# A change to a kernel

A Trainium2 kernel in raw Bass. Each change is traced through the code before it is run; then its result is given, and at the end why.

## The inputs

From the reference program:

~~~python
D_MODEL = 1024
BATCH = 1
SEQ = 256
DEPTH = 1
HEAD_DIM = 64
N_SWA_HEADS = 8
N_SWA_KV = 2
WINDOW = 128
BLOCK = 128
N_DSA_HEADS = 4
N_IDX_HEADS = 4
IDX_DIM = 64
TOPK_MAX = 256
N_MEM_HEADS = 4
MEM_LEN = 256
N_BRANCH = 3
D_FF = 4 * D_MODEL
ROPE_THETA = 10000.0
EPS = 1e-6
SWA_WIDTH = N_SWA_HEADS * HEAD_DIM
SWA_KV_WIDTH = N_SWA_KV * HEAD_DIM
DSA_WIDTH = N_DSA_HEADS * HEAD_DIM
MEM_WIDTH = N_MEM_HEADS * HEAD_DIM
IN_SPLITS = (SWA_WIDTH, SWA_KV_WIDTH, SWA_KV_WIDTH,
             DSA_WIDTH, HEAD_DIM, HEAD_DIM,
             N_IDX_HEADS * IDX_DIM, IDX_DIM, N_IDX_HEADS,
             MEM_WIDTH, N_BRANCH * D_MODEL)
D_IN = sum(IN_SPLITS)
DEPTH_2 = 2
N_A_LAYERS = DEPTH_2 // 2
N_B_LAYERS = DEPTH_2 - N_A_LAYERS
DN_ALPHA = (2.0 * DEPTH_2) ** 0.25
DN_BETA = (8.0 * DEPTH_2) ** -0.25
LN_EPS = 1e-5
FFN_DIM = int(math.ceil(8 * D_MODEL / 3 / 256)) * 256
SGU_HIDDEN = 4 * D_MODEL
SGU_HALF = SGU_HIDDEN // 2
SGU_GROUPS = 8
SGU_CHUNK = 128
N_HEADS = 16
def setup_inputs(seed=0):
    out = dict(first_inputs(seed))
    for name, value in second_inputs(seed + 1).items():
        if name != "x":
            out[name + "_2"] = value
    return out
def setup_inputs(seed=0):
    import zlib
    import numpy as np
    out = dict(_drawn_inputs(seed))
    spreads = {}
    factors = {'g_mix': 3.291,
     'b_gate': 8.0,
     'sinks': 23.624,
     'g_mem': 8.0,
     'g_mlp': 3.131,
     'g_final': 2.758,
     'rel_table_2': 4.062,
     'sgu_ln_g_2': 8.0,
     'sgu_ln_b_2': 51.02,
     'sgu_b_s_2': 4.737,
     'cmp_b1_2': 22.891}
    for name, (base, spread) in spreads.items():
        noise = np.random.default_rng([zlib.crc32(name.encode()), seed]).standard_normal(out[name].shape)
        drawn = base * np.exp(spread * noise) if base else spread * noise
        out[name] = jnp.asarray(drawn.astype(out[name].dtype))
    for name, factor in factors.items():
        out[name] = (out[name] * factor).astype(out[name].dtype)
    return out
~~~

## The kernel

This version passes the check below. Parts that the changes do not touch are left out, as marked.

~~~python
from contextlib import ExitStack
import numpy as np
import concourse.bass as bass
from concourse import mybir
F32 = mybir.dt.float32
I32 = mybir.dt.int32
BF16 = mybir.dt.bfloat16
F32R = mybir.dt.float32r
ACT = mybir.ActivationFunctionType
ALU = mybir.AluOpType
AX = mybir.AxisListType
P = 128
S = 256
NB = S // P
D = 1024
KT = D // P
HD = 64
UNIT = 2048
UC = UNIT // KT
# ... lines 20 to 27 stand in the diff
GONE = -3e38
RMS_EPS, LN_EPS = 1e-6, 1e-5
ALPHA = (2.0 * 2) ** 0.25
C_QS, C_KS, C_VS, C_QD, C_KD, C_VD, C_QI, C_KI, C_WI, C_QM, C_GATE = (
    0, 512, 640, 768, 1024, 1088, 1152, 1408, 1472, 1476, 1732)
N_PROJ = -(-C_GATE // UC)
N_IDX = 4
TOPK = min(256, S // 4)
T_QS, T_KS, T_QD, T_KD, T_QI, T_KI, T_QM, N_TURN = 0, 4, 5, 7, 8, 10, 11, 13
R_COLS = T_QM * P
MLP_CHUNKS = 4 * D // UC
FFN = 2816
FFN_CHUNKS = FFN // UC
# ... lines 41 to 46 left out
NH, NG = 16, 4
N_CMP = S // 16 - 1
CMP_KEYS = [sum(16 * n + 31 <= (b + 1) * P - 1 for n in range(N_CMP)) for b in range(NB)]
# ... lines 50 to 56 stand in the diff
TOK = {0: 3, 1: 5, 3: 8}
def plan_units():
    u = [("proj", i) for i in range(N_PROJ)] + [("memkv", i) for i in range(2)]
# ... lines 60 to 91 left out
def plan_tiles():
    names = []
    def norm(n):
        return [("n", n, b, h) for b in range(NB) for h in range(2)]
    def half_norm(n, b):
        return [("n", n, b, h) for h in range(2)]
# ... lines 98 to 100 left out
    def mix(steps):
        out = []
        for s in steps:
            if s[0] == "G":
                out += [("g", 2 * s[1] + s[2])]
# ... lines 106 to 113 stand in the diff
    names += mix(MIX1)
    names += [("mw", j) for j in range(KT // 2)] + [("mg", ft) for ft in range(KT)]
    names += norm(2)
# ... lines 117 to 137 left out
    held, out, turn = [0] * 8, {}, 0
    for seq, name in enumerate(names):
# ... lines 140 to 155 left out
        else:
            bank, turn = turn % 4, turn + 1
# ... lines 158 to 160 left out
UNITS = {name: i for i, name in enumerate(plan_units())}
SPLITS = dict(UNITS)
SPLIT_NAMES = list(SPLITS)
ORDER = plan_units()
GATES = 12
# ... lines 166 to 172 stand in the diff
        if name not in SPLITS:
            continue
# ... lines 175 to 196 left out
def split_free(name):
    q = SPLITS[name]
    held = [n for n in ORDER if n in SPLITS and SPLITS[n] < q and split_slot(SPLITS[n]) == split_slot(q)]
    return UNITS[held[-1]] + 1 if held else 0
def width(name):
    return KT * (3 * NH if name == ("qg", 0) else UC)
def arrival(u):
    held = [ORDER[j][0] for j in range(u % SLOTS, u + 1, SLOTS)]
    return 16 * (len(held) + held.count("pdm"))
TILES = plan_tiles()
ACC_DONE = {2: ("wout", 3), 3: ("md", MLP_CHUNKS - 1), 4: ("w2", 0, FFN_CHUNKS - 1), 5: ("so", 7),
            6: ("w2", 1, FFN_CHUNKS - 1), 7: ("w2", 2, FFN_CHUNKS - 1), 8: ("wo", 3),
            9: ("w2", 3, FFN_CHUNKS - 1)}
ACC_NORM = {name: n for n, name in ACC_DONE.items()}
# ... lines 211 to 229 left out
def two_blocks(nc, t, out):
    ctx = ExitStack()
    with ctx:
        def sb(name, shape, dt=F32):
            return ctx.enter_context(nc.sbuf_tensor(name, shape, dt))
        def place(offset):
# ... lines 236 to 239 left out
        def sem(name):
            return ctx.enter_context(nc.semaphore(name))
        banks = [ctx.enter_context(nc.psum_tensor(f"bank{i}", [P, 512], F32)) for i in range(8)]
        acc = banks[4:8]
# ... lines 244 to 246 left out
        ring = sb("ring", [P, SLOTS, UNIT])
        resid = sb("resid", [P, NB, D])
        xn = sb("xn", [P, NB, D])
        hT_hi = sb("hT_hi", [P, KT, S], F32R)
        hT_lo = sb("hT_lo", [P, KT, S], F32R)
        act_out = sb("act_out", [P, 4, 512])
        gain_rows = sb("gain_rows", [P, 2, D])
        gain_bc, bias_bc = gain_rows[:, 0, :], gain_rows[:, 1, :]
        place(128)
        with nc.sbuf_tensor("shared_rows", [P, 3 * MLP_BODY * 512], F32) as shared_rows:
# ... lines 257 to 262 left out
        with nc.sbuf_tensor("arena", [P, ARENA], F32) as arena:
            pass
        two = sb("two", [P, 2, KT, S], F32R)
# ... lines 266 to 269 left out
        const = sb("const", [P, N_CONST])
        zeros = sb("zeros", [P, S])
        ones = sb("ones", [1, P])
        colv = sb("colv", [P, N_COLV])
# ... lines 274 to 276 left out
        stats = sb("stats", [P, NB, 4, 6])
        mv = sb("mv", [P, NB, 2])
        msq = sb("msq", [P, NB])
        sd = sb("sd", [P, NB])
        rstd = sb("rstd", [P, NB])
# ... lines 282 to 292 left out
        pos_i = sb("pos_i", [P, NB], I32)
        pos_f = sb("pos_f", [P, NB])
# ... lines 295 to 301 stand in the diff
            at[0] += n
            if len(shape) == 1:
                return a
            names = "abcd"[:len(shape)]
            return a.rearrange("p (%s) -> p %s" % (" ".join(names), " ".join(names)),
                               **{x: s for x, s in zip(names[:-1], shape[:-1])})
# ... lines 308 to 311 left out
        at = [0]
        memt = take(at, NB, D, of=shared_rows)
# ... lines 314 to 319 stand in the diff
        pc = take(at, NB, NH, 32, of=shared_rows)
        pcT = take(at, NG, S, of=shared_rows)
        at = [2 * KT * S]
# ... lines 323 to 326 left out
        at = [2 * KT * S]
        proj = take(at, NB, C_GATE)
# ... lines 329 to 338 left out
        both_hT = (hT_hi, hT_lo)
        both_two = (two[:, 0], two[:, 1])
        at = [0]
# ... lines 342 to 348 left out
        at = [0]
# ... lines 350 to 366 left out
        rel_dram = nc.dram_tensor("rel_scratch", (NH, P, N_REL), F32, kind="Internal")
# ... lines 368 to 371 left out
        row_valid = const[:, K_ROW:K_ROW + 1]
        arrived = [sem(f"arrived{i}") for i in range(SLOTS)]
        half_done = sem("half_done")
# ... lines 375 to 384 stand in the diff
        gb_in = sem("gb_in")
        sgu_in = sem("sgu_in")
# ... lines 387 to 390 left out
        cols_ready = sem("cols_ready")
        var_ready, sd_ready, xn_ready = sem("var_ready"), sem("sd_ready"), sem("xn_ready")
        ht_rounded = sem("ht_rounded")
        angle_ready, trig_ready = sem("angle_ready"), sem("trig_ready")
# ... lines 395 to 416 left out
        def tile_ready(eng, name):
            eng.wait_ge(tile_done, TILES[name][2] + 1)
            return bank_of(name)
        def tile_copied(eng, name):
            eng.wait_ge(tile_read[TILES[name][0]], TILES[name][1] + 1)
        def frees(name):
            return tile_read[TILES[name][0]]
        def two_streams(cols):
            return cols.rearrange("p (t c) -> p c t", t=2)
# ... lines 426 to 435 left out
        def halves(q, n):
            place = split_slot(q)
            if place == EXTRA:
                return [r.rearrange("p k s -> p (k s)")[:, 0:n] for r in both_two]
            at = split_shift(q)
            return [split[:, place, part, at:at + n] for part in range(2)]
        def parts(name, k):
            return [r.rearrange("p (k c) -> p k c", k=k) for r in halves(SPLITS[name], width(name))]
        def chained(eng, step):
            count = [0]
            def link(ins):
                ins.then_inc(step, 1)
                count[0] += 1
                eng.wait_ge(step, count[0])
# ... lines 450 to 493 left out
        def pair_bank(i, p):
            return acc[(4 * i + p) % 3]
# ... lines 496 to 503 stand in the diff
                return w.rearrange("(r k p) c -> r p k c", p=P, k=2)[r]
            w_in = t["w_in"][0]
# ... lines 506 to 510 left out
            def source(name):
# ... lines 512 to 531 left out
            def load(name):
                u = UNITS[name]
                if u >= SLOTS:
                    sp.wait_ge(split_ready, AHEAD + SPLITS[ORDER[u - SLOTS]] + 1)
                if name[0] == "pdm":
                    for j, w in enumerate((t["w_proj_dsa"][0], t["w_proj_mem"][0])):
                        sp.dma_start(ring[:, u % SLOTS, j * D:(j + 1) * D].rearrange("p (k c) -> p k c", k=2),
                                     w.rearrange("(k p) c -> p k c", p=P)[:, :, name[1] * 512:(name[1] + 1) * 512]
                                     ).then_inc(arrived[u % SLOTS], 16)
                    return
                src = source(name)
                n = src.shape[1] * src.shape[2]
                dst = ring[:, u % SLOTS, 0:n].rearrange("p (k c) -> p k c", k=src.shape[1])
                sp.dma_start(dst, src).then_inc(arrived[u % SLOTS], 16)
# ... lines 546 to 548 left out
            def load_loop(first, turns, sources, between=None):
# ... lines 550 to 555 left out
                with sp.Fori(1, turns) as i:
                    for k, src in enumerate(sources):
                        s = (u + k) % SLOTS
                        view = src(i)
                        dst = ring[:, s, :].rearrange("p (k c) -> p k c", k=view.shape[1])
                        split = sp.snap(i * BODY + (AHEAD + q + k - SLOTS + 1))
                        sp.wait_ge(split_ready, split)
                        sp.dma_start(dst, view).then_inc(arrived[s], 16)
            def column(w, c):
                return lambda i: w[:, :, bass.ds(sp.snap(i * (c[0] * UC) + c[1] * UC), UC)]
            def rows(w, c):
                return lambda i: w[bass.ds(sp.snap(i * c[0] + c[1]), 1)].rearrange("r p k c -> (r p) k c")
            def second_cmp():
                sp.wait_ge(cmp_used, 1)
                load_cmp(1, 0)
                sp.wait_ge(tile_done, TILES[("cr", 0)][2] + 1)
                load_cmp(1, 1)
            def ffn(f):
# ... lines 574 to 576 left out
                for k in range(FFN_BODY):
                    body += [column(w1[f], (FFN_BODY, k + 1)), column(w3[f], (FFN_BODY, k + 1)),
                             rows(w2[f], (FFN_BODY, k))]
                load_loop(("w1", f, 1), (FFN_CHUNKS - 1) // FFN_BODY, body, second_cmp if f == 2 else None)
                load(("w2", f, FFN_CHUNKS - 1))
# ... lines 582 to 592 stand in the diff
            some("memkv", 2)
            some("gate", 12)
# ... lines 595 to 610 left out
            sp.wait_ge(unit_used, UNITS[("w2", 1, FFN_CHUNKS - 1)] + 1)
# ... lines 612 to 620 left out
            for b in range(NB):
                for h in range(2):
                    sp.wait_ge(xn_ready, 4 * 9 + 2 * b + h + 1)
                    sp.dma_start(out[0, b * P:(b + 1) * P, h * 512:(h + 1) * 512],
                                 resid[:, b, h * 512:(h + 1) * 512]).then_inc(stored, 16)
            sp.wait_ge(stored, 16 * 4)
        @block.tensor
        def _(pe):
            owed = [0]
            def mm(o, lhsT, rhs, start, stop):
                ins = pe.matmul(o, lhsT, rhs, start=start, stop=stop)
                return ins
            def settle(ins):
                if owed[0]:
                    ins.then_inc(unit_used, owed[0])
                    owed[0] = 0
            def open_tile(name):
                b, held, _ = TILES[name]
                if held:
                    pe.wait_ge(tile_read[b], held)
                return banks[b]
            def have(name):
                if name in SPLITS:
                    pe.wait_ge(split_ready, AHEAD + SPLITS[name] + 1)
                else:
                    u = UNITS[name]
                    pe.wait_ge(arrived[u % SLOTS], arrival(u))
            def turn(o, a, n=P):
                return pe.transpose(o, a, ident[0:n, 0:n])
            def passes(k, last):
                return ((0, 0, k == 0, False), (0, 1, False, False), (1, 0, False, k == last))
            def up_T_split(o, unit, c0, n, norm=None, act=both_hT):
                for k in range(KT):
                    if norm is not None:
                        normed(norm, NB - 1, k)
                    for w, a, start, stop in passes(k, KT - 1):
                        ins = mm(o, unit[w][:, k, c0:c0 + n], two_streams(act[a][:, k, :]), start, stop)
# ... lines 658 to 669 stand in the diff
                        ins = mm(o, act[a][:, k, b * P:(b + 1) * P], two_streams(unit[w][:, k, 0:n]), start,
                                 stop)
                        if start:
                            settle(ins)
                return ins
# ... lines 675 to 693 left out
            def down_last(before, last, n):
                units = [before]
                def add(u, b, h, ks=range(2)):
                    unit, act = units[u]
# ... lines 698 to 706 left out
                add(1, 0, 0).then_inc(half_done, 1)
                add(1, 0, 1).then_inc(half_done, 1)
                add(0, 1, 0)
                add(1, 1, 0).then_inc(half_done, 1)
                add(0, 1, 1).then_inc(unit_used, 1)
                for h in range(2):
                    if n < 9:
                        turn_rows(n, 0, h)
# ... lines 715 to 721 stand in the diff
                    ins = turn(o[:, k * P:(k + 1) * P], rows[:, b, (h * 4 + k) * P:(h * 4 + k + 1) * P])
                    if k == 0:
                        settle(ins)
                ins.then_inc(tile_done, 1)
# ... lines 726 to 729 left out
            def down_all(kind, n):
                def unit(i):
# ... lines 732 to 735 left out
                for i in range(2):
                    down_split(*unit(i), opens=i == 0)
                down_last(unit(2), lambda: unit(3), n)
# ... lines 739 to 782 stand in the diff
                up_T_split(o[:, 0:S], parts(("memkv", 0), KT), f * P, P, None if f else 1, both_two).then_inc(tile_done, 1)
            owed[0] += 1
            have(("memkv", 1))
            for b in range(NB):
                o = open_tile(("mv", b))
                up_tok_split(o[:, 0:S], parts(("memkv", 1), KT), S, b, None, both_two).then_inc(tile_done, 1)
            owed[0] += 1
            def gate(i, f):
                have(("gate", i))
                o = open_tile(("g", 2 * i + f))
                up_T_split(o[:, 0:S], parts(("gate", i), KT), f * P, P).then_inc(tile_done, 1)
# ... lines 794 to 796 left out
            for i in range(-(-N_TURN // 2)):
                o = open_tile(("turn", i))
                for j in range(2 * i, min(2 * i + 2, N_TURN)):
                    for b in range(NB):
                        src = roped[:, b, j * P:(j + 1) * P] if j < T_QM else \
# ... lines 802 to 807 left out
                tile_copied(pe, ("turn", i))
            tile_copied(pe, ("mk", 1))
            tile_copied(pe, ("mv", 1))
# ... lines 811 to 816 left out
                tiles = [open_pair(("I", 2 * half + a)) for a in range(2)]
# ... lines 818 to 1301 left out
            unit, rows = wo(1)
# ... lines 1303 to 1305 left out
            down_half(unit, rows, 1).then_inc(unit_used, 1)
            pair_values(N_PAIR - 1)
            down_last(wo(2), lambda: wo(3), 8)
            ffn(3)
# ... lines 1310 to 1324 stand in the diff
                free = split_free(name) if i is None else i * BODY + (u - SPLIT + 1)
                act.wait_ge(arrived[u % SLOTS], (0 if i is None else i * (16 * BODY // SLOTS)) + arrival(u))
                if i is not None or free:
                    act.wait_ge(unit_used, free)
                if name == ("wout", 3):
                    act.wait_ge(unit_used, UNITS[("pdm", 1)] + 1)
                elif name == ("so", 7):
                    act.wait_ge(hid_ready, MLP_CHUNKS + FFN_CHUNKS + 8)
                act.activation(halves(q if i is None else q + BODY, n)[0], ring[:, u % SLOTS, 0:n],
                               ACT.Copy).then_inc(hi_ready, 1)
            def round_next(name, k):
                round_unit(ORDER[UNITS[name] + k])
            def deviation(n, b):
                act.wait_ge(var_ready, NB * n + b + 1)
# ... lines 1339 to 1378 stand in the diff
                deviation(n, 0)
                round_turned(n, 0)
                if between:
                    round_unit(between)
                deviation(n, 1)
                if after:
                    after()
                round_turned(n, 1)
            def copy_tile(name, dst, cols=S):
                o = tile_ready(act, name)
                act.activation(dst, o[:, 0:cols], ACT.Copy).then_inc(frees(name), 1)
            def copy_streams(name, dst, cols=S, scale=1.0):
                o = tile_ready(act, name)
                act.activation(in_order(dst), from_streams(o[:, 0:cols]), ACT.Copy, scale=scale).then_inc(frees(name), 1)
# ... lines 1393 to 1417 stand in the diff
            for b in range(NB):
                copy_streams(("mv", b), vm[:, b, :])
            round_unit(("gate", 2))
            def gate(i, f):
                f += 2 * i
                o = tile_ready(act, ("g", f))
# ... lines 1424 to 1429 stand in the diff
                copy_tile(("turn", i), qkT[:, 2 * i:2 * i + n, :].rearrange("p a s -> p (a s)"), n * S)
            gate(0, 1)
# ... lines 1432 to 1441 left out
            def copy_probs(n):
                tiles = attention(n)
                for p in range(4):
# ... lines 1445 to 1448 left out
                    dst = probT[:, (4 * n + p) % 4].rearrange("p a k q -> p a (k q)")[:, :, 0:w]
                    src = o[:, :].rearrange("p (a s) -> p a s", a=2)[:, :, 0:w]
                    act.activation(dst, src, ACT.Copy).then_inc(frees(("T", n, p)), 1)
            def copy_out(n):
                act.wait_ge(pv_done, 4 * n + 4)
                dst, src = out_place(n, 0)
                act.activation(dst, src, ACT.Copy).then_inc(o_rounded, 1)
# ... lines 1456 to 1728 left out
        def _(dve):
            link = chained(dve, dve_step)
            dve.sem_inc(split_ready, AHEAD)
            def angles():
                dve.wait_ge(const_in, 16)
# ... lines 1734 to 1751 left out
                dve.tensor_scalar(ang[:, 3], ang[:, 1], -1.0, float(np.pi / 2), ALU.mult, ALU.add).then_inc(angle_ready, 1)
            def low_unit(name, i=None, offset=0):
                u, q = UNITS[name] + offset, SPLITS[name] + offset
                dve.wait_ge(hi_ready, (0 if i is None else i * BODY) + (q + 1))
                if i is None and ORDER[u - 1] in BY_POOL:
                    dve.wait_ge(split_ready, AHEAD + q)
                n = width(name)
                hi, lo = halves(q if i is None else q + BODY, n)
# ... lines 1760 to 1809 stand in the diff
                else:
                    dve.wait_ge(half_done, 3 * (n - 2) + 2 * b + h + 1)
                r = resid[:, b, h * 512:(h + 1) * 512].rearrange("p (t c) -> p t c", t=2)
# ... lines 1813 to 1816 left out
            def add(n, b, h):
                add_rows(n, b, h)
                add_stats(b, h)
            def finish(n, b):
# ... lines 1821 to 1825 left out
                ins.then_inc(var_ready, 1)
                if b == 0:
                    dve.wait_ge(gb_in, gain_loads(n))
                dst = xn if n == 2 else resid
                for h in range(2):
                    cols = slice(h * 512, (h + 1) * 512)
# ... lines 1832 to 1834 left out
                    else:
                        if h == 0:
                            dve.wait_ge(var_ready, NB * n + b + 1)
                        link(dve.scalar_tensor_tensor(out=d, in0=r, scalar=mv[:, b, 0:1], in1=gain_bc[:, cols],
                                                      op0=ALU.subtract, op1=ALU.mult))
                    if h == 0:
                        dve.wait_ge(sd_ready, NB * n + b + 1)
# ... lines 1842 to 1847 left out
                    ins.then_inc(xn_ready, 1)
            def low_turned(n, b, h):
                name = ("n", n, b, h)
# ... lines 1851 to 1858 stand in the diff
                finish(n, 0)
                add_rows(n, 1, 0)
                if n < 9:
                    low_turned(n, 0, 0)
                add_stats(1, 0)
                if n < 9:
                    low_turned(n, 0, 1)
                add(n, 1, 1)
                finish(n, 1)
# ... lines 1868 to 1891 stand in the diff
                v = proj[:, :, c0:c0 + nh * HD].rearrange("p b (h e) -> p b h e", e=HD)
                x1, x2 = v[:, :, :, 0:32], v[:, :, :, 32:64]
                sin, cos = (trig[:, i].unsqueeze(2).to_broadcast([P, NB, nh, 32]) for i in range(2))
# ... lines 1895 to 2382 left out
        def _(pool):
            link = chained(pool, pool_step)
            def low_unit(name):
                q, u = SPLITS[name], UNITS[name]
                hi, lo = halves(q, UNIT)
                pool.wait_ge(hi_ready, q + 1)
                pool.wait_ge(split_ready, AHEAD + q)
                pool.tensor_tensor(lo, ring[:, u % SLOTS, :], hi.bitcast(F32), ALU.subtract).then_inc(split_ready, 1)
# ... lines 2391 to 2394 left out
            def load_rows(n):
                if n > 2:
                    pool.wait_ge(xn_ready, 4 * n)
                if n < 4:
                    row = t["g_mlp"][0] if n == 2 else t["g_final"]
                    pool.dma_start(gain_bc, row.partition_broadcast(P)).then_inc(gb_in, 16)
                else:
                    l, j = (n - 4) // 3, (n - 4) % 3
                    pool.dma_start(gain_bc, t["ln_g_2"][l, j].partition_broadcast(P)).then_inc(gb_in, 16)
                    pool.dma_start(bias_bc, t["ln_b_2"][l, j].partition_broadcast(P)).then_inc(gb_in, 16)
# ... lines 2405 to 2410 stand in the diff
            for ft in range(KT):
                pool.wait_ge(gated_parts, ft + 1)
                link(pool.tensor_tensor(gate_tile(ft), gate_tile(ft), gate_tile(8 + ft), ALU.add))
                pool.tensor_tensor(gate_tile(ft), gate_tile(ft), gate_tile(16 + ft), ALU.add).then_inc(merged_raw, 1)
# ... lines 2415 to 2422 left out
            rows = rel_dram.ap().rearrange("h (r i) n -> (h r) i n", r=P // NH)
# ... lines 2424 to 2439 left out
            pool.dma_start(sgu_g, t["sgu_ln_g_2"][0].partition_broadcast(P)).then_inc(sgu_in, 16)
            chunk_of_first(6)
            pool.dma_start(sgu_b, t["sgu_ln_b_2"][0].partition_broadcast(P)).then_inc(sgu_in, 16)
# ... lines 2443 to 2474 left out
    consts = np.zeros((P, N_CONST), np.float32)
# ... lines 2476 to 2495 left out
    consts, onehot = shape_constants()
# ... lines 2497 to 2505 left out
~~~

## The check

Each version is built for the chip and then run in the instruction-level simulator with its race detector on. The run must end, and the outputs must be finite and agree with the reference within bounds. A version can fail by a data race, a semaphore race, a deadlock, NaN or inf, wrong values, a read of memory that it has not written, or a refusal by the build. The simulator fills memory that was never written with NaN and refuses most reads of bytes that still belong to an earlier tile.

## Change 1, to the kernel above

~~~diff
--- before.py
+++ after.py
@@ -20,8 +20,9 @@
 SLOTS = 3
 SPLIT = 3
 AHEAD = SLOTS - 1
-WARM_FIRST = 6
-WARM_START = 12
+WARM_START = 9
+WARM_TURN = 3
+WARM_FIRST = 4
 PROBS = 4
 BODY = 6
 NEG = -1e30
@@ -50,7 +51,7 @@
 N_REL = 2 * P + P - 1
 N_FFN = 4
 MLP_BODY, FFN_BODY = 3, 2
-V_GMIX, V_GMEM, V_GMLP, V_GFIN, V_LNG, V_LNB, V_BG, N_VEC = 0, 1, 2, 3, 4, 10, 16, 19
+V_BG, N_VEC = 0, 3
 V_B1, V_PE, N_COLV = KT * N_VEC, KT * N_VEC + 4, KT * N_VEC + 4 + 32
 K_ID, K_SWA, K_CAUSAL, K_FREQ, K_ROW, N_CONST = 0, 128, 384, 640, 672, 673
 KV_ORDER = (3, 5, 0, 1, 2, 4)
@@ -106,8 +107,9 @@
             elif s[0] == "T":
                 out += [("T", s[1], p) for p in range(4)]
         return out
-    names += half_norm(0, 0) + [("vec",)] + half_norm(0, 1)
-    names += [("p", i, b) for i in range(5) for b in range(NB)] + norm(1)
+    names += half_norm(0, 0) + [("p", 0, 0)] + half_norm(0, 1) + [("p", 1, 0), ("p", 0, 1), ("p", 1, 1)]
+    names += [("p", i, b) for i in range(2, 4) for b in range(NB)]
+    names += half_norm(1, 0) + [("p", 4, 0)] + half_norm(1, 1) + [("p", 4, 1), ("vec",)]
     names += [("p", i, b) for i in range(5, N_PROJ) for b in range(NB)]
     names += [("mk", f) for f in range(2)] + [("mv", b) for b in range(NB)]
     names += [("g", 0)] + [("turn", i) for i in range(-(-N_TURN // 2))] + [("g", 1)]
@@ -166,7 +168,7 @@
 EXTRA = SPLIT
 LAST = {("wout", 3), ("md", MLP_CHUNKS - 1), ("so", 7), ("wo", 3)} | {("w2", f, FFN_CHUNKS - 1) for f in range(N_FFN)}
 SECOND = {("w3", 0, 0), ("sv", 1), ("w3", 1, 0), ("kv", 5), ("q", 0), ("w3", 3, 0)}
-BY_POOL = SECOND | {("pdm", 1)}
+BY_POOL = SECOND | {("pdm", 1), ("proj", 0)}
 def plan_split_slots():
     slots, turn = [], 0
     for name in ORDER:
@@ -295,7 +297,6 @@
         trig = sb("trig", [P, 2, NB, 32])
         ang = sb("ang", [P, 4, NB, 32])
         probT = act_out[:].rearrange("p a (x k q) -> p a x k q", x=2, k=2)
-        hT_tmp = act_out[:].rearrange("p a (x s) -> p (a x) s", x=2)
         def take(at, *shape, of=None):
             n = int(np.prod(shape))
             a = (arena if of is None else of)[:, at[0]:at[0] + n]
@@ -314,6 +315,7 @@
         vec_rows = take(at, D, of=shared_rows)[0:N_VEC]
         pe_rows = take(at, P, of=shared_rows)[0:32]
         b1_rows = take(at, P, of=shared_rows)[0:4]
+        g_mix_row = take(at, D, of=shared_rows)[0:1]
         roped = take([0], NB, R_COLS, of=shared_rows)
         rel = [xn_flat.rearrange("p (h s) -> p h s", s=S), take([0], NH // 2, S, of=shared_rows)]
         at = [NH // 2 * S]
@@ -375,10 +377,12 @@
         unit_used = sem("unit_used")
         hi_ready = sem("hi_ready")
         split_ready = sem("split_ready")
-        hT_rounded, hT_ready = sem("hT_rounded"), sem("hT_ready")
+        hT_rounded = sem("hT_rounded")
+        first_in, first_hi, first_lo = sem("first_in"), sem("first_hi"), sem("first_lo")
+        g_mix_in, g_mix_ready, g_mem_in = sem("g_mix_in"), sem("g_mix_ready"), sem("g_mem_in")
         tile_done = sem("tile_done")
         tile_read = [sem(f"tile_read{i}") for i in range(8)]
-        x_in = [sem(f"x_in{b}") for b in range(NB)]
+        x_in = [[sem(f"x_in{b}{h}") for h in range(2)] for b in range(NB)]
         mem_in, ident_in, const_in, vec_in, rel_in, sink_ld, pos_in = (
             sem(n) for n in ("mem_in", "ident_in", "const_in", "vec_in", "rel_in", "sink_ld", "pos_in"))
         fills = sem("fills")
@@ -496,8 +500,11 @@
         block = ctx.enter_context(nc.Block())
         @block.sync
         def _(sp):
-            for b in range(NB):
-                sp.dma_start(resid[:, b, :], t["x"][0, b * P:(b + 1) * P, :]).then_inc(x_in[b], 16)
+            def load_x(b, h):
+                sp.dma_start(resid[:, b, h * 512:(h + 1) * 512], t["x"][0, b * P:(b + 1) * P, h * 512:(h + 1) * 512]
+                             ).then_inc(x_in[b][h], 16)
+            for h in range(2):
+                load_x(0, h)
             def up(w, c0, n=UC):
                 return w.rearrange("(k p) c -> p k c", p=P)[:, :, c0:c0 + n]
             def down(w, r):
@@ -582,11 +589,19 @@
             def some(kind, n):
                 for i in range(n):
                     load((kind, i))
-            load(("proj", 0))
-            sp.wait_ge(vec_in, 16 * 9)
-            sp.dma_start(const[:, P:N_CONST], t["consts"][:, P:N_CONST]).then_inc(const_in, 16)
+            def load_first(h):
+                dst = ring[:, 0, h * 4 * UC:(h + 1) * 4 * UC].rearrange("p (k c) -> p k c", k=4)
+                sp.dma_start(dst, source(("proj", 0))[:, 4 * h:4 * h + 4, :]).then_inc(arrived[0] if h else first_in, 16)
+            load_first(0)
+            load_first(1)
+            for h in range(2):
+                load_x(1, h)
             load(("proj", 1))
             load(("proj", 2))
+            sp.dma_start(const[:, P:N_CONST], t["consts"][:, P:N_CONST]).then_inc(const_in, 16)
+            sp.dma_start(vec_rows, t["b_gate"].rearrange("a (r d) -> (a r) d", d=D)).then_inc(vec_in, 16)
+            sp.dma_start(b1_rows, t["cmp_b1_2"].rearrange("s (m p) -> (s m) p", p=P)).then_inc(vec_in, 16)
+            sp.dma_start(pe_rows, t["cmp_pe_2"].rearrange("s (j o) d -> (s j) (o d)", o=2)).then_inc(vec_in, 16)
             sp.dma_start(memt, t["mem"][0].rearrange("(b p) d -> p b d", p=P)).then_inc(mem_in, 16)
             for i in range(3, N_PROJ):
                 load(("proj", i))
@@ -658,12 +673,13 @@
                         if start:
                             settle(ins)
                 return ins
-            def up_tok_split(o, unit, n, b, norm=None, act=both_hT, turns=None, hidden=None):
+            def up_tok_split(o, unit, n, b, norm=None, act=both_hT, turns=None, turned_rows=1,
+                             hidden=None):
                 for k in range(KT):
                     if norm is not None:
                         normed(norm, b, k)
                     if turns is not None and k in (4, 6):
-                        turn_rows(turns, 1, (k - 4) // 2)
+                        turn_rows(turns, turned_rows, (k - 4) // 2)
                     if hidden is not None and k == 6:
                         hidden(0)
                     for w, a, start, stop in passes(k, KT - 1):
@@ -715,7 +731,7 @@
                     ins = add(1, 1, 1, (h,))
                 ins.then_inc(unit_used, 1)
             def turn_rows(n, b, h):
-                rows = xn if n == 2 else resid
+                rows = xn if n <= 2 else resid
                 pe.wait_ge(xn_ready, 4 * n + 2 * b + h + 1)
                 o = open_tile(("n", n, b, h))
                 for k in range(4):
@@ -739,44 +755,64 @@
             def keep_warm(n):
                 nil = zeros[:, :].bitcast(BF16)
                 for _ in range(n):
-                    settle(mm(acc[0][:, :], nil[:, 0:P], nil[:, 0:512], True, True))
-            def norm(n, b):
-                pe.wait_ge(xn_ready, 4 * n + 2 * b + 2)
-                for h in range(2):
-                    o = open_tile(("n", n, b, h))
-                    for k in range(4):
-                        ins = turn(o[:, k * P:(k + 1) * P], xn[:, b, (h * 4 + k) * P:(h * 4 + k + 1) * P])
-                        if k == 0:
-                            settle(ins)
-                    ins.then_inc(tile_done, 1)
+                    settle(mm(acc[2][:, :], nil[:, 0:P], nil[:, 0:512], True, True))
             def normed(n, b, k):
                 if k % 4 == 0:
-                    if n < 2:
-                        pe.wait_ge(hT_ready, 4 * n + 2 * b + k // 4 + 1)
+                    tile_copied(pe, ("n", n, b, k // 4))
+            def spread_gain():
+                pe.wait_ge(g_mix_in, 16)
+                for h in range(2):
+                    settle(mm(acc[h][:, :], ones[:, :], g_mix_row[:, h * 512:(h + 1) * 512], True, True
+                              ).then_inc(g_mix_ready, 1))
+            def proj_unit(i, b, norm=None, **extra):
+                have(("proj", i))
+                n = min(UC, C_GATE - i * UC)
+                o = open_tile(("p", i, b))
+                up_tok_split(o[:, 0:n], parts(("proj", i), KT), n, b, norm, **extra).then_inc(tile_done, 1)
+                owed[0] += b
+            def first_unit(b):
+                unit = parts(("proj", 0), KT)
+                o = open_tile(("p", 0, b))
+                rows = slice(b * P, (b + 1) * P)
+                for h in range(2):
+                    ks = range(4 * h, 4 * h + 4)
+                    pe.wait_ge(hi_ready if h else first_hi, 1)
+                    pe.wait_ge(hT_rounded, 2 * b + h + 1)
+                    for k in ks:
+                        mm(o[:, 0:UC], hT_hi[:, k, rows], two_streams(unit[0][:, k, :]), k == 0, False)
+                    if h:
+                        have(("proj", 0))
                     else:
-                        tile_copied(pe, ("n", n, b, k // 4))
+                        pe.wait_ge(first_lo, 1)
+                    for k in ks:
+                        mm(o[:, 0:UC], hT_hi[:, k, rows], two_streams(unit[1][:, k, :]), False, False)
+                    tile_copied(pe, ("n", 0, b, h))
+                    for k in ks:
+                        ins = mm(o[:, 0:UC], hT_lo[:, k, rows], two_streams(unit[0][:, k, :]), False, k == KT - 1)
+                ins.then_inc(tile_done, 1)
+                owed[0] += b
             pe.wait_ge(fills, 1)
             keep_warm(WARM_START)
+            spread_gain()
+            keep_warm(WARM_TURN)
             pe.wait_ge(ident_in, 16)
-            norm(0, 0)
-            pe.wait_ge(vec_in, 16 * 9)
-            o = open_tile(("vec",))
-            for k in range(KT):
-                turn(o[:, k * N_VEC:(k + 1) * N_VEC], vec_rows[:, k * P:(k + 1) * P], N_VEC)
-            turn(o[:, V_B1:V_B1 + 4], b1_rows, 4)
-            turn(o[:, V_PE:V_PE + 32], pe_rows, 32).then_inc(tile_done, 1)
-            norm(0, 1)
+            for h in range(2):
+                turn_rows(0, 0, h)
             keep_warm(WARM_FIRST)
-            for i in range(N_PROJ):
-                have(("proj", i))
+            first_unit(0)
+            proj_unit(1, 0, turns=0)
+            first_unit(1)
+            proj_unit(1, 1)
+            for i in range(2, N_PROJ):
                 for b in range(NB):
-                    o = open_tile(("p", i, b))
-                    n = min(UC, C_GATE - i * UC)
-                    up_tok_split(o[:, 0:n], parts(("proj", i), KT), n, b, None if i else 0).then_inc(tile_done, 1)
-                owed[0] += 1
+                    proj_unit(i, b, turns=1 if i == 4 else None, turned_rows=b)
                 if i == 4:
-                    for b in range(NB):
-                        norm(1, b)
+                    pe.wait_ge(vec_in, 16 * 3)
+                    o = open_tile(("vec",))
+                    for k in range(KT):
+                        settle(turn(o[:, k * N_VEC:(k + 1) * N_VEC], vec_rows[:, k * P:(k + 1) * P], N_VEC))
+                    turn(o[:, V_B1:V_B1 + 4], b1_rows, 4)
+                    turn(o[:, V_PE:V_PE + 32], pe_rows, 32).then_inc(tile_done, 1)
             have(("memkv", 0))
             for f in range(2):
                 o = open_tile(("mk", f))
@@ -1310,15 +1346,8 @@
         @block.scalar
         def _(act):
             link = chained(act, act_step)
+            act.dma_start(g_mix_row, t["g_mix"]).then_inc(g_mix_in, 16)
             act.dma_start(const[:, 0:P], t["consts"][:, 0:P]).then_inc(ident_in, 16)
-            for row, n, src in ((V_GMIX, 1, t["g_mix"]), (V_GMEM, 1, t["g_mem"]), (V_GMLP, 1, t["g_mlp"]),
-                                (V_GFIN, 1, t["g_final"].rearrange("(a d) -> a d", a=1)),
-                                (V_LNG, 6, t["ln_g_2"].rearrange("l n d -> (l n) d")),
-                                (V_LNB, 6, t["ln_b_2"].rearrange("l n d -> (l n) d")),
-                                (V_BG, 3, t["b_gate"].rearrange("a (r d) -> (a r) d", d=D))):
-                act.dma_start(vec_rows[row:row + n, :], src).then_inc(vec_in, 16)
-            act.dma_start(b1_rows, t["cmp_b1_2"].rearrange("s (m p) -> (s m) p", p=P)).then_inc(vec_in, 16)
-            act.dma_start(pe_rows, t["cmp_pe_2"].rearrange("s (j o) d -> (s j) (o d)", o=2)).then_inc(vec_in, 16)
             def round_unit(name, i=None, offset=0):
                 u, q = UNITS[name] + offset, SPLITS[name] + offset
                 n = width(name)
@@ -1339,40 +1368,13 @@
                 src = msq[:, b:b + 1] if n < 4 else mv[:, b, 1:2]
                 act.activation(sd[:, b:b + 1], src, ACT.Sqrt,
                                bias=eps[:, 0:1] if n < 4 else eps[:, 1:2]).then_inc(sd_ready, 1)
-            def gain(n, b, h):
-                if n == 1 and b == 0:
-                    act.wait_ge(hT_ready, 4)
-                name = ("n", n, b, h)
-                o = tile_ready(act, name)
-                for k in range(4):
-                    kt = 4 * h + k
-                    g = colv[:, kt * N_VEC + n:kt * N_VEC + n + 1]
-                    bias = colv[:, kt * N_VEC + V_LNB + n - 4:kt * N_VEC + V_LNB + n - 3] if n >= 4 else zeros[:, 0:1]
-                    ins = act.activation(hT_tmp[:, kt, b * P:(b + 1) * P], o[:, k * P:(k + 1) * P], ACT.Identity,
-                                         bias=bias, scale=g)
-                ins.then_inc(frees(name), 1)
-            def round_half(n, b, h):
-                hi = both_two[0] if n == 1 else hT_hi
-                tile_copied(act, ("n", n, b, h))
-                act.activation(hi[:, 4 * h:4 * h + 4, b * P:(b + 1) * P], hT_tmp[:, 4 * h:4 * h + 4, b * P:(b + 1) * P],
-                               ACT.Copy).then_inc(hT_rounded, 1)
-            def turned(n, between=None):
-                gain(n, 0, 0)
-                round_half(n, 0, 0)
-                gain(n, 0, 1)
-                round_half(n, 0, 1)
-                if n:
-                    gain(n, 1, 0)
-                round_half(n, 1, 0)
-                if between:
-                    between()
-                round_half(n, 1, 1)
             def load_table(func):
                 act.activation(table[:], eps[:, 0:1], func)
             def round_turned(n, b):
+                hi = two[:, 0] if n == 1 else hT_hi
                 for h in range(2):
                     o = tile_ready(act, ("n", n, b, h))
-                    act.activation(hT_hi[:, 4 * h:4 * h + 4, b * P:(b + 1) * P],
+                    act.activation(hi[:, 4 * h:4 * h + 4, b * P:(b + 1) * P],
                                    o[:, :].rearrange("p (k s) -> p k s", k=4), ACT.Copy).then_inc(hT_rounded, 1)
             def norm(n, between, after=None):
                 load_table(ACT.Sqrt)
@@ -1393,25 +1395,38 @@
             act.wait_ge(fills, 1)
             load_table(ACT.Sqrt)
             deviation(0, 0)
+            def round_first(h):
+                hi, _ = halves(0, UNIT)
+                cols = slice(h * 4 * UC, (h + 1) * 4 * UC)
+                act.wait_ge(arrived[0] if h else first_in, 16)
+                act.activation(hi[:, cols], ring[:, 0, cols], ACT.Copy).then_inc(hi_ready if h else first_hi, 1)
+            def copy_proj(i, b):
+                n = min(UC, C_GATE - i * UC)
+                copy_streams(("p", i, b), proj[:, b, i * UC:i * UC + n], n)
+            round_first(0)
+            round_turned(0, 0)
+            round_first(1)
+            round_unit(("proj", 1))
             deviation(0, 1)
-            round_unit(("proj", 0))
-            act.wait_ge(cols_ready, 1)
-            turned(0, lambda: round_unit(("proj", 1)))
+            copy_proj(0, 0)
             round_unit(("proj", 2))
-            ahead = ORDER[3:]
-            for i in range(N_PROJ):
-                n = min(UC, C_GATE - i * UC)
+            round_turned(0, 1)
+            copy_proj(1, 0)
+            copy_proj(0, 1)
+            round_unit(("proj", 3))
+            copy_proj(1, 1)
+            act.wait_ge(angle_ready, 1)
+            act.activation(trig[:], ang[:, 2:4], ACT.Sin).then_inc(trig_ready, 1)
+            round_unit(("proj", 4))
+            for b in range(NB):
+                deviation(1, b)
+            ahead = ORDER[5:]
+            for i in range(2, N_PROJ):
                 for b in range(NB):
-                    copy_streams(("p", i, b), proj[:, b, i * UC:i * UC + n], n)
-                if i == 1:
-                    act.wait_ge(angle_ready, 1)
-                    act.activation(trig[:], ang[:, 2:4], ACT.Sin).then_inc(trig_ready, 1)
-                if i == 4:
-                    turned(1)
+                    if i == 4:
+                        round_turned(1, b)
+                    copy_proj(i, b)
                 round_unit(ahead.pop(0))
-                if i == 2:
-                    deviation(1, 0)
-                    deviation(1, 1)
             for f in range(2):
                 copy_streams(("mk", f), kmT[:, f, :])
             round_unit(ahead.pop(0))
@@ -1424,6 +1439,7 @@
                 row = (f % 8) * N_VEC + V_BG + f // 8
                 act.activation(in_order(gate_tile(f)), from_streams(o[:, 0:S]), ACT.Tanh, scale=0.5,
                                bias=colv[:, row:row + 1]).then_inc(frees(("g", f)), 1)
+            act.wait_ge(cols_ready, 1)
             gate(0, 0)
             for i in range(-(-N_TURN // 2)):
                 n = min(2, N_TURN - 2 * i)
@@ -1760,50 +1776,30 @@
                 dve.tensor_tensor(lo, ring[:, u % SLOTS, 0:n], hi.bitcast(F32), ALU.subtract).then_inc(split_ready, 1)
             def low_next(name, k):
                 low_unit(ORDER[UNITS[name] + k])
-            def norm_rows(n):
+            def rows_deviation(n, b):
                 src = memt if n == 1 else resid
-                if n == 1:
-                    dve.wait_ge(mem_in, 16)
-                for b in range(NB):
+                for h in range(2):
                     if n == 0:
-                        dve.wait_ge(x_in[b], 16)
-                    for h in range(2):
-                        ins = dve.bn_stats(stats[:, b, h, :], src[:, b, h * 512:(h + 1) * 512])
-                    link(ins)
-                    link(dve.bn_aggr(mv[:, b, :], stats[:, b, 0:2, :]))
-                    dve.scalar_tensor_tensor(out=msq[:, b:b + 1], in0=mv[:, b, 0:1], scalar=mv[:, b, 0:1],
-                                             in1=mv[:, b, 1:2], op0=ALU.mult, op1=ALU.add).then_inc(var_ready, 1)
-                    dve.wait_ge(sd_ready, NB * n + b + 1)
-                    link(dve.reciprocal(rstd[:, b:b + 1], sd[:, b:b + 1]))
-                    if n == 1 and b == 0:
-                        for bb in range(NB):
-                            for h in range(2):
-                                dve.wait_ge(tile_done, TILES[("n", 0, bb, h)][2] + 1)
-                    dve.tensor_scalar(xn[:, b, :], src[:, b, :], rstd[:, b:b + 1], None, ALU.mult).then_inc(xn_ready, 2)
-            def norm_turned(n):
-                hi, lo = both_two if n == 1 else both_hT
-                def gain(h):
-                    name = ("n", n, 1, h)
-                    o = tile_ready(dve, name)
-                    for k in range(4):
-                        kt = 4 * h + k
-                        g = colv[:, kt * N_VEC + n:kt * N_VEC + n + 1]
-                        ins = dve.tensor_scalar(hT_tmp[:, kt, P:S], o[:, k * P:(k + 1) * P], g, None, ALU.mult)
-                    ins.then_inc(frees(name), 1)
-                def low(b, h):
-                    cols, ks = slice(b * P, (b + 1) * P), slice(4 * h, 4 * h + 4)
-                    if b and (h or n == 0):
-                        tile_copied(dve, ("n", n, 1, h))
-                    dve.wait_ge(hT_rounded, 2 * NB * n + 2 * b + h + 1)
-                    dve.tensor_tensor(lo[:, ks, cols], hT_tmp[:, ks, cols], hi[:, ks, cols].bitcast(F32),
-                                      ALU.subtract).then_inc(hT_ready, 1)
-                low(0, 0)
-                if n == 0:
-                    gain(0)
-                low(0, 1)
-                gain(1)
-                low(1, 0)
-                low(1, 1)
+                        dve.wait_ge(x_in[b][h], 16)
+                    ins = dve.bn_stats(stats[:, b, h, :], src[:, b, h * 512:(h + 1) * 512])
+                link(ins)
+                link(dve.bn_aggr(mv[:, b, :], stats[:, b, 0:2, :]))
+                dve.scalar_tensor_tensor(out=msq[:, b:b + 1], in0=mv[:, b, 0:1], scalar=mv[:, b, 0:1],
+                                         in1=mv[:, b, 1:2], op0=ALU.mult, op1=ALU.add).then_inc(var_ready, 1)
+            def scale_rows(n, b):
+                dve.wait_ge(sd_ready, NB * n + b + 1)
+                link(dve.reciprocal(rstd[:, b:b + 1], sd[:, b:b + 1]))
+                for h in range(2):
+                    cols = slice(h * 512, (h + 1) * 512)
+                    if n == 0:
+                        dve.wait_ge(g_mix_ready, h + 1)
+                    dve.scalar_tensor_tensor(out=xn[:, b, cols], in0=(memt if n else resid)[:, b, cols],
+                                             scalar=rstd[:, b:b + 1], in1=gain_bc[:, cols] if n else acc[h][:, :],
+                                             op0=ALU.mult, op1=ALU.mult).then_inc(xn_ready, 1)
+            def first_low():
+                dve.wait_ge(first_hi, 1)
+                hi, lo = (r[:, 0:4 * UC] for r in halves(0, UNIT))
+                dve.tensor_tensor(lo, ring[:, 0, 0:4 * UC], hi.bitcast(F32), ALU.subtract).then_inc(first_lo, 1)
             def add_rows(n, b, h):
                 if b and h:
                     dve.wait_ge(unit_used, UNITS[ACC_DONE[n]] + 1)
@@ -1851,8 +1847,9 @@
                 dve.wait_ge(hT_rounded, 4 * n + 2 * b + h + 1)
                 o = tile_ready(dve, name)
                 place = (slice(None), slice(4 * h, 4 * h + 4), slice(b * P, (b + 1) * P))
-                dve.tensor_tensor(hT_lo[place], o[:, :].rearrange("p (k s) -> p k s", k=4),
-                                  hT_hi[place].bitcast(F32), ALU.subtract).then_inc(frees(name), 1)
+                hi, lo = (two[:, 0], two[:, 1]) if n == 1 else (hT_hi, hT_lo)
+                dve.tensor_tensor(lo[place], o[:, :].rearrange("p (k s) -> p k s", k=4),
+                                  hi[place].bitcast(F32), ALU.subtract).then_inc(frees(name), 1)
             def norm(n):
                 add(n, 0, 0)
                 add(n, 0, 1)
@@ -1868,24 +1865,41 @@
                 if n < 9:
                     for h in range(2):
                         low_turned(n, 1, h)
-            norm_rows(0)
+            rows_deviation(0, 0)
+            scale_rows(0, 0)
+            first_low()
+            for h in range(2):
+                low_turned(0, 0, h)
+            rows_deviation(0, 1)
+            low_unit(("proj", 1))
+            scale_rows(0, 1)
+            for h in range(2):
+                low_turned(0, 1, h)
+            low_unit(("proj", 2))
+            angles()
+            low_unit(("proj", 3))
+            dve.wait_ge(mem_in, 16)
+            rows_deviation(1, 0)
+            low_unit(("proj", 4))
+            dve.wait_ge(g_mem_in, 16)
+            for bb in range(NB):
+                for h in range(2):
+                    dve.wait_ge(tile_done, TILES[("n", 0, bb, h)][2] + 1)
+            scale_rows(1, 0)
+            rows_deviation(1, 1)
+            scale_rows(1, 1)
+            low_unit(("proj", 5))
+            for h in range(2):
+                low_turned(1, 0, h)
+            low_unit(("proj", 6))
+            for h in range(2):
+                low_turned(1, 1, h)
             o = tile_ready(dve, ("vec",))
             dve.tensor_copy(colv[:], o[:, 0:N_COLV]).then_inc(frees(("vec",)), 1)
             tile_copied(dve, ("vec",))
-            half_bias = colv[:, 0:KT * N_VEC].rearrange("p (k v) -> p k v", v=N_VEC)[:, :, V_BG:V_BG + 3]
+            half_bias = colv[:, 0:KT * N_VEC]
             link(dve.tensor_scalar(half_bias, half_bias, 0.5, None, ALU.mult))
             dve.sem_inc(cols_ready, 1)
-            low_unit(("proj", 0))
-            norm_turned(0)
-            low_unit(("proj", 1))
-            low_unit(("proj", 2))
-            angles()
-            low_unit(("proj", 3))
-            low_unit(("proj", 4))
-            low_unit(("proj", 5))
-            norm_rows(1)
-            low_unit(("proj", 6))
-            norm_turned(1)
             low_unit(("memkv", 0))
             dve.wait_ge(trig_ready, 1)
             def rope(c0, nh, places):
@@ -2405,6 +2419,11 @@
             pool.dma_start(pos_i[:], t["positions"].rearrange("a (b p) -> p (a b)", p=P),
                            allow_slow_non_contiguous=True).then_inc(pos_in, 16)
             pool.dma_start(sinks[:], t["sinks"].partition_broadcast(P)).then_inc(sink_ld, 16)
+            pool.wait_ge(hi_ready, 1)
+            pool.wait_ge(first_lo, 1)
+            hi, lo = (r[:, 4 * UC:UNIT] for r in halves(0, UNIT))
+            pool.tensor_tensor(lo, ring[:, 0, 4 * UC:UNIT], hi.bitcast(F32), ALU.subtract).then_inc(split_ready, 1)
+            pool.dma_start(gain_bc, t["g_mem"][0].partition_broadcast(P)).then_inc(g_mem_in, 16)
             pool.wait_ge(tile_done, TILES[("T", 3, 3)][2] + 1)
             load_rows(2)
             low_unit(("pdm", 1))
~~~

### Trace

1. Hunks in order.
- Warm constants change; `N_VEC` falls from 19 to 3.
- The tile order is interleaved, and `("proj", 0)` joins `BY_POOL`.
- `hT_tmp` goes; `g_mix_row` is carved from `shared_rows`.
- `first_in/first_hi/first_lo`, `g_mix_in/g_mix_ready/g_mem_in` and four `x_in` semaphores appear; `hT_ready` goes.
- SP halves the x and `proj 0` loads and takes over the vector loads.
- PE gains `spread_gain`, `first_unit` and `proj_unit`; `keep_warm` moves to `acc[2]`.
- ACT and DVE replace the gain/round path of norms 0 and 1 with `round_turned`/`low_turned`.
- Pool splits half of `proj 0` and loads `g_mem`.

2. Space of `shared_rows`: 3·3·512 = 4608 floats. memt takes 2048, `vec_rows` 1024, `pe_rows` 128, `b1_rows` 128, `g_mix_row` 1024, ending at 4352. It fits. `roped` spans 2·1408 = 2816 floats and overlaps memt and `vec_rows`, but the rope definition in the DVE stream follows `tile_ready(dve, ("vec",))`, by which time PE has read the rows.

3. Tile order against PE order. Names: n000, n001, p00, n010, n011, p10, p01, p11. PE issues `turn_rows(0,0,h)`, `first_unit(0)`, then `proj_unit(1,0,turns=0)`, whose k=4 and k=6 turn n010 and n011 before p10 increments `tile_done`. `turns is not None` accepts 0. Next come p01, p11, p20..p31; p40 encloses n100/n101 and p41 encloses n110/n111, then vec. This matches the list.

4. Banks by `turn % 4`: n000→0, n001→1, p00→2, n010→3, n011→0, p10→1, p01→2, p11→3, p20→0, p21→1, p30→2, p31→3, n100→0, n101→1, p40→2, n110→3, n111→0, p41→1. Does a turn inside an open accumulation hit its bank? p10 (1) encloses 3 and 0; p40 (2) encloses 0 and 1; p41 (1) encloses 3 and 0. No overlap, so no `start` clears another group's bits.

5. Split of `proj 0`. ACT: `first_hi` after half 0, `hi_ready`=1 after half 1. DVE: `first_low` gives `first_lo`. Pool waits `hi_ready` 1 and `first_lo` 1, then increments `split_ready`. DVE's `sem_inc(split_ready, AHEAD)` puts 2 there first. Could Pool's increment meet it unordered? `first_lo` comes from DVE after that `sem_inc`. DVE's `low_unit(("proj",1))` sees `ORDER[0] in BY_POOL` and waits 2+1 = 3. The count stays ordered.

6. Slot 0 reuse: `load(("proj",3))` waits `split_ready` ≥ 2+0+1 = 3, which follows ACT's second half and DVE's first half by Pool's two waits. `first_in` takes the first half and `arrived[0]` the second, 16 each, so `arrival(3)` = 32 holds.

7. `first_unit` operands. First-half hi: `first_hi`; second: `hi_ready`; first-half lo: `first_lo`; second: `have(("proj", 0))`, i.e. 3. `hT_hi`: `hT_rounded` ≥ 2b+h+1, which `round_turned` raises in that order. `hT_lo`: `tile_copied`, bank 0≥1, 1≥1, 3≥1, 0≥2. The products are hi·hi, hi·lo and lo·hi, as in `passes`. Only k=0 starts and only the last k=7 stops.

8. `unit_used`: `owed += b` leaves 0 after p00 and p10, 1 after p01. p11's first matmul settles unit 0; p20 settles unit 1; p40 settles unit 3 at k=0, before its turns; vec's first turn settles unit 4; p60 settles unit 5. ACT's `round_unit(("proj",3))`, taking three split slots, needs 1. p11 can start, because bank 3 needs only n010's DVE release.

9. Deadlock trace, first part. DVE: deviation rows, scale 0, `first_low`, low n000/n001, rows 1, low proj 1, scale 1. ACT: `deviation(0,0)`, round half 0, round n000/n001, half 1, proj 1, `deviation(0,1)`. The second scale needs sd 2, which needs var 2, issued before low proj 1. PE inside p10 waits `xn_ready` 3 and 4, and neither supplier needs p10. `copy_proj(0,0)` needs p00, already complete in PE order.

10. Middle part. ACT's proj 4 rounding needs `unit_used` 2, at p20's first matmul, which needs split proj 2 and bank 0 counted 2. `deviation(1,1)` needs `scale_rows(1,0)`, which needs low proj 4, `g_mem_in`, and n011's `tile_done`; all come before. Round proj 6 needs 4, from p40's k=0, whose bank 2 needs `copy_proj(3,0)`, ahead of it on ACT.

11. Last part. p40's turns need bank 0 at 3 (p20) and bank 1 at 3 (p21). p41 opens bank 1 at 4, released by `low_turned(1,0,1)`. Between them on DVE is only low proj 6 later, whose `hi_ready` 7 is set. memkv 0 needs `unit_used` 5 from vec's first turn. `ahead = ORDER[5:]` pops 5, 6, 7, 8, 9 for i=2..6, so gate 1 is next as before. No cycle.

12. Gain in PSUM. `spread_gain` fills banks 4 and 5, warm matmuls only bank 6. DVE reads `acc[h]` after `g_mix_ready` ≥ h+1; it is the only PSUM input of `scalar_tensor_tensor`, which the Trainium skill's one-PSUM-input rule for VectorE allows. A later PE write there follows `turn_rows(0,1,1)`'s wait for `xn_ready` 4, hence both reads.

13. Two readers of one norm tile: ACT rounds, DVE subtracts. Can they collide? The skill says even two reads of one bank and quadrant raise an error, but `dve.wait_ge(hT_rounded, 4 * n + 2 * b + h + 1)` orders them, and only DVE frees the tile. For memory rows, values 5..8 follow 1..4.

14. `gain_bc` for norm 1: Pool's DMA, `g_mem_in` 16, then DVE. `load_rows(2)` overwrites it only after T(3,3), after PE's wait for `xn_ready` 8. For `xn`, `scale_rows(1,0)` waits all four n0 tiles. PE's read of `two` waits the last releases through `normed(1, 1, k)`.

15. Removed waits. `cols_ready` moves to before `gate(0, 0)`, the first printed ACT use of `colv`. Gate rows `(f % 8) * 3 + f // 8` match the 3-column turns, and `half_bias` spans 0:24. The fill of `ones`, now read behind `fills` ≥ 1, is left out, as are other possible users of removed names.

16. Weighing: no printed line yields a fault. The riskiest new access is DVE's read of banks 4 and 5 against later PE writes, closed by `pe.wait_ge(xn_ready, 4 * n + 2 * b + h + 1)`. The split `proj 0` count is closed by Pool's wait on `first_lo`. The forecast is a pass, with the unseen fills as residual risk.

Verdict before the run: it passes the check (chance of passing: 77 in 100).

### Result

The version passed the check. It also gave the right result on a Trainium2 chip.

## Why change 1 passed

A near version failed with a semaphore race:

~~~text
SemaphoreRace: DVE (I-10871) waits for semaphore $122 x_in0 >= 16, which can be met by SP (I-52) (incremented it to 16) and also by SP (I-53) (incremented it to 32): on hardware the wait may pass after either.
~~~

From that version to this one (the hunks that bear on the fault; 2 others are left out):

~~~diff
--- before.py
+++ after.py
@@ -205,5 +205,5 @@
 def arrival(u):
     held = [ORDER[j][0] for j in range(u % SLOTS, u + 1, SLOTS)]
-    return 16 * (len(held) + held.count("pdm") + (u % SLOTS == UNITS[("proj", 0)]))
+    return 16 * (len(held) + held.count("pdm"))
 TILES = plan_tiles()
 ACC_DONE = {2: ("wout", 3), 3: ("md", MLP_CHUNKS - 1), 4: ("w2", 0, FFN_CHUNKS - 1), 5: ("so", 7),
@@ -379,9 +379,9 @@
         split_ready = sem("split_ready")
         hT_rounded = sem("hT_rounded")
-        first_hi, first_lo = sem("first_hi"), sem("first_lo")
+        first_in, first_hi, first_lo = sem("first_in"), sem("first_hi"), sem("first_lo")
         g_mix_in, g_mix_ready, g_mem_in = sem("g_mix_in"), sem("g_mix_ready"), sem("g_mem_in")
         tile_done = sem("tile_done")
         tile_read = [sem(f"tile_read{i}") for i in range(8)]
-        x_in = [sem(f"x_in{b}") for b in range(NB)]
+        x_in = [[sem(f"x_in{b}{h}") for h in range(2)] for b in range(NB)]
         mem_in, ident_in, const_in, vec_in, rel_in, sink_ld, pos_in = (
             sem(n) for n in ("mem_in", "ident_in", "const_in", "vec_in", "rel_in", "sink_ld", "pos_in"))
@@ -503,5 +503,5 @@
             def load_x(b, h):
                 sp.dma_start(resid[:, b, h * 512:(h + 1) * 512], t["x"][0, b * P:(b + 1) * P, h * 512:(h + 1) * 512]
-                             ).then_inc(x_in[b], 16)
+                             ).then_inc(x_in[b][h], 16)
             for h in range(2):
                 load_x(0, h)
@@ -592,5 +592,5 @@
             def load_first(h):
                 dst = ring[:, 0, h * 4 * UC:(h + 1) * 4 * UC].rearrange("p (k c) -> p k c", k=4)
-                sp.dma_start(dst, source(("proj", 0))[:, 4 * h:4 * h + 4, :]).then_inc(arrived[0], 16)
+                sp.dma_start(dst, source(("proj", 0))[:, 4 * h:4 * h + 4, :]).then_inc(arrived[0] if h else first_in, 16)
             load_first(0)
             load_first(1)
@@ -1396,6 +1399,6 @@
                 hi, _ = halves(0, UNIT)
                 cols = slice(h * 4 * UC, (h + 1) * 4 * UC)
-                act.wait_ge(arrived[0], 16 * (h + 1))
-                act.activation(hi[:, cols], ring[:, 0, cols], ACT.Copy).then_inc(first_hi, 1)
+                act.wait_ge(arrived[0] if h else first_in, 16)
+                act.activation(hi[:, cols], ring[:, 0, cols], ACT.Copy).then_inc(hi_ready if h else first_hi, 1)
             def copy_proj(i, b):
                 n = min(UC, C_GATE - i * UC)
@@ -1778,5 +1781,5 @@
                 for h in range(2):
                     if n == 0:
-                        dve.wait_ge(x_in[b], 16 * (h + 1))
+                        dve.wait_ge(x_in[b][h], 16)
                     ins = dve.bn_stats(stats[:, b, h, :], src[:, b, h * 512:(h + 1) * 512])
                 link(ins)
~~~

The easiest place to break is the halved loading. Block 0 of x now arrives by two SP DMAs, and DVE starts `bn_stats` on the first half while the second may still be in flight.

In the near version both halves did `.then_inc(x_in[b], 16)` and DVE waited `16 * (h + 1)`. The message names it: the wait for `x_in0 >= 16` can be met by SP I-52 and also by SP I-53. The Trainium skill's DMA page gives the rule: completion is not in issue order, and each engine of a DMA adds its own +1, so two DMAs in flight on one semaphore can make up 16 before the first has landed.

This version has one semaphore per half, `x_in[b][h]`, and waits 16 on it, so only one DMA can meet each wait.

`proj 0` was built the same way there: both halves incremented `arrived[0]`, and ACT waited `16 * (h + 1)`. The message does not name that pair; a failure there is likely, not run. Here half 0 signals `first_in` and half 1 `arrived[0]`, so `arrival` needs no extra term. The next increment of `arrived[0]`, from `load(("proj", 3))`, waits for `split_ready` 3, which follows ACT's wait through `hi_ready` and Pool. The kernel before the change loaded each x block with one DMA.

The trace in hindsight. The forecast was right. Steps 5 to 7 and 9 to 11 carry it: `split_ready` reaches 3 only after both halves of `proj 0` are split, and no wait cycle appears. But the risk that the near run exposed was not tested: step 1 lists "four `x_in` semaphores" and no later step asks why each half needs its own. Step 6 counts `first_in` and `arrived[0]` without naming the shared-semaphore hazard, and step 16 ranks the PSUM gain read as riskiest instead. Steps 4 and 8 rest partly on left-out planning lines for banks and split slots, and step 15 leaves the fill of `ones` open; the simulator pass and the correct chip result settle these for the runs made.

To carry over. When one DMA is split so that its consumer can start on the first part, check that each part in flight has its own semaphore: on a shared one, the wait for the first part can be met by the second's increments.
